# A change to a kernel

A Trainium2 kernel in raw Bass. Each change is traced through the code before it is run; then its result is given, and at the end why.

## The inputs

From the reference program:

~~~python
D_MODEL = 2048
BATCH = 1
SEQ = 128
DEPTH = 1
DEC_BATCH = 1
DEC_SEQ = 512
PAST_LEN = 128
GRID_W = 64
D_RNN = 1024
RNN_BLOCKS = 8
RNN_BS = D_RNN // RNN_BLOCKS
CONV_W = 4
CONV_LEFT = 2
LRU_C = 8.0
N_HEADS = 8
HD = 64
VD = 2 * HD
QK_W = N_HEADS * 2 * HD
ATT_W = N_HEADS * VD
Q_BLOCK = 128
ROPE_BASE = 10000.0
ROPE_AXIS_DIM = HD // 2
N_EXPERTS = 16
D_EXPERT = 1024
EC_FACTOR = 2
EPS = 1e-6
IN_COLS = 2 * D_RNN + 2 * QK_W + ATT_W + 2 * D_MODEL
SPLITS = (D_RNN, 2 * D_RNN, 2 * D_RNN + QK_W, 2 * D_RNN + 2 * QK_W, 2 * D_RNN + 2 * QK_W + ATT_W)
kernel_name = 'hybrid_diffusion_rglru_diffattn_ec'
~~~

The reference program's inputs, by name, type and shape:

~~~text
x_prompt: float32 [1, 128, 2048]
x_sample: float32 [1, 512, 2048]
cache_k: float32 [1, 1, 128, 8, 128]
cache_v: float32 [1, 1, 128, 8, 128]
state_rnn: float32 [1, 1, 2, 1024]
c: float32 [1, 2048]
c_ctx: float32 [2048]
w_mod: float32 [1, 2048, 12288]
b_mod: float32 [1, 12288]
g_pre1: float32 [1, 2048]
g_post1: float32 [1, 2048]
g_pre2: float32 [1, 2048]
g_post2: float32 [1, 2048]
w_in: float32 [1, 2048, 9216]
conv_w: float32 [1, 4, 1024]
conv_b: float32 [1, 1024]
lru_wr: float32 [1, 2, 8, 128, 128]
lru_br: float32 [1, 2, 1024]
lru_wi: float32 [1, 2, 8, 128, 128]
lru_bi: float32 [1, 2, 1024]
lru_lam: float32 [1, 2, 1024]
lam_q1: float32 [1, 64]
lam_k1: float32 [1, 64]
lam_q2: float32 [1, 64]
lam_k2: float32 [1, 64]
g_sub: float32 [1, 128]
w_a_out: float32 [1, 1024, 2048]
w_b_out: float32 [1, 1024, 2048]
w_o: float32 [1, 2048, 2048]
w_router: float32 [1, 2048, 16]
w_e_gate: float32 [1, 16, 2048, 1024]
w_e_up: float32 [1, 16, 2048, 1024]
w_e_down: float32 [1, 16, 1024, 2048]
~~~

## The kernel

This version passes the check below. Parts that the changes do not touch are left out, as marked.

~~~python
from contextlib import ExitStack
import numpy as np
import concourse.bass as bass
from concourse import mybir
F32 = mybir.dt.float32
F32R = mybir.dt.float32r
U32 = mybir.dt.uint32
ALU = mybir.AluOpType
ACT = mybir.ActivationFunctionType
AX = mybir.AxisListType
P = 128
D = 2048
N_LAT, N_CTX = 512, 128
N_TOK = N_LAT + N_CTX
TT = N_TOK // P
HALF = N_TOK // 2
KT = D // P
# ... lines 18 to 23 left out
D_EXP = 1024
# ... lines 25 to 31 left out
NRAW = 4
NHL = 2
INC = 32
NEH = 3
NSLOT = 8
UNITS = 24
QUADS = [8, 2, 8, 8, 4, 8, NE * 6]
# ... lines 39 to 49 stand in the diff
    row, col = (pos // GRID_W).astype(np.float32), (pos % GRID_W).astype(np.float32)
    axis = HD // 2
    inv = (np.float32(10000.0) ** (-np.arange(0, axis, 2, dtype=np.float32) / np.float32(axis))).astype(np.float32)
    ang = np.concatenate([row[:, None] * inv, col[:, None] * inv], axis=-1).astype(np.float32)
# ... lines 54 to 56 left out
class Own:
    def __init__(self, eng, sem):
        self.eng, self.sem, self.n, self.off = eng, sem, 0, 0
    def done(self, ins):
        ins.then_inc(self.sem, 1)
        self.n += 1
    def settle(self):
        self.eng.wait_ge(self.sem, self.n + self.off)
    def enter(self, it, per):
        self.start, self.per, self.off = self.n, per, it * per
    def leave(self, count):
        assert self.n - self.start == self.per, (self.n - self.start, self.per)
        self.n, self.off = self.start + count * self.per, 0
def trunk(nc, a, out_ctx, out_lat, out_k, out_v, out_state):
    ctx = ExitStack()
    with ctx:
        base = -(-nc.sbuf_base // 64) * 64
        top = {"at": base}
        def at(name, shape, dt, offset):
            size = int(np.prod(shape[1:])) * 4
            assert offset % 32 == 0 and offset + size <= nc.sbuf_usable_end, (name, offset, size)
            return nc.alloc_sbuf_tensor_at(name, shape, dt, offset=offset)
# ... lines 79 to 82 left out
        def sem(name):
            return ctx.enter_context(nc.semaphore(name))
        def dram(name, shape):
            return nc.dram_tensor(name, shape, F32).ap()
        UB = D * 4
        raw_at = area(NRAW * UB)
        raw = at("raw", [P, NRAW, D], F32, raw_at)
        split_at = area(NHL * UB)
        w_hi = at("w_hi", [P, NHL, D], F32R, split_at)
        w_lo = at("w_lo", [P, NHL, D], F32R, area(NHL * UB))
# ... lines 93 to 99 left out
        misc = at("misc", [P, 32], F32, area(128))
        stats = at("stats", [P, 64], F32, area(256))
        state_col = at("state_col", [P, 2 * NB], F32, area(64))
        eps_col, lam_col, gsub_col, ones_col = (misc[:, i:i + 1] for i in range(4))
        s0 = top["at"]
        s_end = nc.sbuf_usable_end
        PLACED = {}
        def place(at0, items):
            o, made = at0, {}
            for name, shape, dt in items:
                made[name] = at(name, shape, dt, o)
                PLACED[name] = o
                o += -(-int(np.prod(shape[1:])) * 4 // 64) * 64
            assert o <= s_end, (o, s_end)
            return made
        zT = at("zT", [P, KT, N_TOK], F32, rb)
# ... lines 116 to 137 stand in the diff
                       ("q_in", [P, N_TOK], F32),
                       ("q", [P, N_TOK], F32), ("k", [P, N_TOK], F32),
                       ("k_all", [P, PAST + N_TOK], F32),
                       ("k_past", [P, P], F32), ("k_new", [P, P], F32), ("v", [P, TT + 1, P], F32),
# ... lines 142 to 148 left out
        reg1 = PLACED["probs"]
        L = place(reg1, [(n, [P, N_TOK], F32) for n in
                         ("lr0", "la0", "ld0", "lr1", "la1", "li0", "li1", "ld1")])
        mix = at("mix", [P, KT, N_TOK], F32, s0)
        lg = misc[:, 8:24]
        G = place(s0 + KT * N_TOK * 4, [("gate", [P, 2, 2, N_TOK], F32), ("mix_b", [P, N_TOK], F32)])
        t_out = at("t_out", [P, TT, D], F32, s0)
        late = s0 + TT * UB + 6016
# ... lines 157 to 195 left out
        assert raw2_at + 3 * UB <= rb + KT * N_TOK * 4
# ... lines 197 to 200 left out
        assert PLACED["idx_e"] + 64 <= late, PLACED["idx_e"] - s0 - TT * UB
        state_rows = at("state_rows", [2 * NB, P], F32, rb + UB)
        ps = ctx.enter_context(nc.psum_tensor("ps", [P, 8, 512], F32))
# ... lines 204 to 209 left out
        d_f = dram("d_f", [N_TOK, D])
        raw_loaded = [sem(f"raw_loaded{i}") for i in range(2 * NRAW)]
        mod_loaded = [sem(f"mod_loaded{i}") for i in range(NMOD)]
        hi_ready = sem("hi_ready")
        lo_ready = sem("lo_ready")
# ... lines 215 to 221 stand in the diff
            "sqrt_x", "xn_ready", "x_turned", "xt_act", "xt_dve", "b_loaded", "m_row_ready", "m_stored",
            "zero_stored", "row_act", "mod_used", "mod_hi", "mod_lo", "mod_summed", "rows3_turned", "a1_ready", "tok_hi", "tok_lo",
            "bank_done", "bank_taken", "v_stored", "in_a_done", "in_taken", "in_stored",
            "rope_loaded", "xr_loaded", "lruw_loaded", "gr_loaded", "q_loaded", "k_loaded", "kp_loaded",
# ... lines 226 to 237 left out
            "aff_ready", "affT_done",
            "affT_taken", "top_ready", "topT_done", "wr_loaded",
            "idx_ready", "gathered", "xsT_done", "xs_hi_done", "xs_lo_done", "silu_done", "up_half", "hid_done", "hidT_done",
# ... lines 241 to 247 stand in the diff
                 "y_done": ("x2_ready", TT)}
        for name, (early, _) in LATER.items():
            S[name] = S[early]
        CREDIT = {"mod_used": KT, "m_row_ready": 1, "bank_taken": TT, "v_free": 1, "in_taken": 2, "stage_free": 2,
# ... lines 252 to 256 left out
        def wait(eng, name, value):
            eng.wait_ge(S[name], value + (LATER[name][1] if name in LATER else CREDIT.get(name, 0)))
        def used(n):
            return 2 * n + 2 * NHL
        def half_of(p):
            return slice(p * 1024, (p + 1) * 1024)
        def split_hi(act, quad, j, fine=False):
            quad, j = quad + j // NRAW, j % NRAW
            u = quad * NRAW + j
            act.wait_ge(raw_loaded[j], (quad + 1) * INC)
            for p in range(2 if fine else 1):
                act.wait_ge(halves_used, 2 * u + (p + 1 if fine else 2))
                s = half_of(p) if fine else slice(0, D)
                act.activation(w_hi[:, j % NHL, s], raw[:, j, s], ACT.Copy).then_inc(hi_ready, 1 if fine else 2)
        def split_lo(dve, quad, j, fine=False):
            quad, j = quad + j // NRAW, j % NRAW
            u = quad * NRAW + j
            for p in range(2 if fine else 1):
                dve.wait_ge(hi_ready, 2 * u + (p + 1 if fine else 2))
                s = half_of(p) if fine else slice(0, D)
                dve.tensor_tensor(w_lo[:, j % NHL, s], raw[:, j, s], w_hi[:, j % NHL, s].bitcast(F32),
                                  ALU.subtract).then_inc(lo_ready, 1 if fine else 2)
        def raw_slot(k):
            j = k % NSLOT
            return raw[:, j, :] if j < NRAW else (raw2[:, 1, :], raw2[:, 2, :], raw3[:], raw2[:, 0, :])[j - NRAW]
        def exp_loads(e, k):
            return (Q_EXP * INC if k % NSLOT < NRAW else 0) + (UNITS // NSLOT * e + k // NSLOT + 1) * 16
        def exp_unit(e, k):
            return Q_EXP * NRAW + e * UNITS + k
        def exp_split_hi(act, e, k):
            first = isinstance(e, int) and e == 0 and k < NEH
            act.wait_ge(raw_loaded[k % NSLOT], exp_loads(e, k))
            act.wait_ge(halves_used, used(Q_EXP * NRAW) if first else 2 * exp_unit(e, k))
            act.activation(we_hi[:, k % NEH, :], raw_slot(k), ACT.Copy).then_inc(hi_ready, 2)
        def exp_split_lo(dve, e, k):
            dve.wait_ge(hi_ready, 2 * exp_unit(e, k) + 2)
            TTn = dve.tensor_tensor
            TTn(we_lo[:, k % NEH, :], raw_slot(k), we_hi[:, k % NEH, :].bitcast(F32), ALU.subtract
# ... lines 295 to 308 stand in the diff
            else:
                eng.sem_inc(phase, 1)
            eng.wait_ge(phase, 4 * k)
        def o_banks(ps_, c):
            return (3 * (c % 2), 3) if ps_ == 0 else (2 * (c % 2), 2)
        def o_bank_wait(eng, ps_, c, i):
# ... lines 315 to 317 left out
            else:
                eng.wait_ge(halves_used, used((Q_O + 4 * ps_ + c + 1) * 4))
# ... lines 320 to 331 left out
        def _(sp):
            def load(quad, j, parts):
                sp.wait_ge(lo_ready, 2 * (quad * NRAW + j + 1))
                for dst, src in parts:
                    sp.dma_start(dst, src).then_inc(raw_loaded[j], INC // 2)
# ... lines 337 to 355 left out
            def mod_tiles(g, n):
                for k in range(MOD_FROM[n], MOD_FROM[n] + MOD_TILES[n]):
                    if k >= NMOD:
                        wait(sp, "mod_used", g * KT + k + 1 - NMOD)
# ... lines 360 to 363 left out
                    sp.dma_start(mod_raw[:, k % NMOD, :], w_mod[k * P:(k + 1) * P, (g + 2) * D:(g + 3) * D]
                                 ).then_inc(mod_loaded[k % NMOD], 16)
# ... lines 366 to 379 left out
            sp.wait_ge(halves_used, used(Q_AB * 4))
# ... lines 381 to 415 left out
            def expert(e):
                for k in range(UNITS):
                    u, first = exp_unit(e, k), isinstance(e, int) and k < NSLOT
                    if not first:
                        sp.wait_ge(lo_ready, 2 * u - 6)
                    elif k < NRAW:
                        sp.wait_ge(lo_ready, 2 * u + 2)
                    elif k == 4:
                        sp.wait_ge(halves_used, used(Q_EXP * 4))
# ... lines 425 to 428 left out
                    if k < KT:
                        src = (wg, wu)[k // 8][bass.ds(e * D + k % 8 * 2 * P, 2 * P), :].rearrange(
                            "(p j) f -> p (j f)", j=2)
                    else:
                        src = wd[bass.ds(e * D_EXP + (k - KT) * P, P), :]
                    sp.dma_start(raw_slot(k), src).then_inc(raw_loaded[k % NSLOT], 16)
# ... lines 435 to 437 left out
            for v in range(2):
                sp.wait_ge(lo_ready, 2 * NRAW + 2 * (exp_unit(NE - 1, KT + v) + 1))
                sp.dma_start(G2[:, v, :], row(d_vec[4 + v:5 + v, :])).then_inc(S["g2_loaded"], 16)
        @block.gpsimd
        def _(pool):
            give(pool, "v_free", "stage_free", "g_stage_free", "k_new_free", "o_n_free", "ye_free")
            def plain():
                pool.sem_inc(S["passed"], 1)
# ... lines 446 to 448 left out
            def flat(x):
                return x.rearrange("(r p) -> r p", p=P)
            def heads(x):
                return x.rearrange("t h e -> t (h e)")
            r2 = A["rows2"]
            loads = [(r2[0:32, :], a["conv_w"][0].rearrange("t (b p) -> (t b) p", p=P)),
                     (r2[32:40, :], flat(a["conv_b"][0])),
                     (r2[40:56, :], a["lru_br"][0].rearrange("d (b p) -> (d b) p", p=P)),
                     (r2[56:72, :], a["lru_bi"][0].rearrange("d (b p) -> (d b) p", p=P)),
# ... lines 458 to 463 stand in the diff
                pool.dma_start(dst, src).then_inc(par_loaded, 16)
# ... lines 465 to 475 stand in the diff
                               ).then_inc(S["v_stored"], 16)
                stored("v_stored", c * 32 + 32, "v_free")
            for u in range(32):
# ... lines 479 to 481 left out
                if u % 8 == 7:
                    g = u // 8
                    pool.wait_ge(S["mod_summed"], g + 1)
                    pool.dma_start(m_row2[:], a["b_mod"][0:1, (g + 2) * D:(g + 3) * D].to_broadcast([2, D])
                                   ).then_inc(S["b_loaded"], 16)
                    wait(pool, "m_row_ready", g + 3)
                    pool.dma_start(d_mod[:, (g + 2) * D:(g + 3) * D], m_row2[:]).then_inc(S["m_stored"], 16)
            pool.wait_ge(S["zero_stored"], TT * 16)
            change(pool, 2, False)
            def load_head(h):
# ... lines 492 to 495 left out
                turns = (("k", "k_turn", 24, "k_loaded"), ("q_in", "q_turn", 16, "q_loaded"))
# ... lines 497 to 544 left out
            for i, (g, gain) in enumerate(((4, "g_pre2"), (2, "g_post1"), (5, "g_post2"))):
                for v in range(2):
                    sl = slice(32 * i + 16 * v, 32 * i + 16 * v + 16)
                    pool.dma_start(vec_rows[sl, :], flat(d_mod[v, g * D:(g + 1) * D])).then_inc(S["vrow_loaded"], 16)
                    pool.dma_start(gain_rows[sl, :], flat(a[gain][0])).then_inc(S["vrow_loaded"], 16)
# ... lines 550 to 565 left out
            def x_tile(q):
                t = ORDER[q]
                src = a["x_sample"][0][t * P:(t + 1) * P, :] if t < TT - 1 else a["x_prompt"][0]
                pool.dma_start(x_t[:, q % 2, :], src).then_inc(S[f"xt_loaded{q % 2}"], 16)
            def bcast(x):
                return x.to_broadcast([P, D])
            pool.wait_ge(halves_used, used((Q_O + 4) * 4))
# ... lines 573 to 589 left out
            def gather(e):
                pool.wait_ge(S["idx_ready"], e + 1)
                plain()
# ... lines 593 to 595 left out
            def scatter(e):
                wait(pool, "ye_ready", 2 * e + 2)
                plain()
                pool.indirect_dma_start(d_f, bass.IndirectOffsetOnAxis(T["sidx"][0:CAP, 0:1], 0), E["ye"][0:CAP, :],
                                        None, compute_op=ALU.add).then_inc(S["scattered"], 16)
                stored("scattered", (e + 1) * 16, "ye_free")
            gather(0)
            with pool.Fori(0, NE - 1) as e:
                gather(e + 1)
                scatter(e)
            scatter(NE - 1)
            change(pool, 5, False)
        @block.scalar
        def _(act):
# ... lines 610 to 630 stand in the diff
                act.activation(stats[:, 8 + t:9 + t], stats[:, t:t + 1], ACT.Sqrt, bias=eps_col, scale=1.0 / D
                               ).then_inc(S["sqrt_x"], 1)
            def take_x(t):
                for kq in (0, 2):
                    act.wait_ge(S["x_turned"], 4 * t + kq + 1)
                    act.activation(xT[:, 4 * kq:4 * kq + 4, t * P:(t + 1) * P],
                                   ps[:, 4 + kq, :].rearrange("p (k n) -> p k n", k=4), ACT.Copy
                                   ).then_inc(S["xt_act"], 1)
            def tokens(k):
                for v, s in ((0, slice(0, N_LAT)), (1, slice(N_LAT, N_TOK))):
                    own.done(act.activation(xT[:, k, s], xT[:, k, s], ACT.Identity, scale=A["A1"][:, v, k:k + 1],
# ... lines 642 to 668 stand in the diff
                for k in range(4 * kq, 4 * kq + 4):
                    if k % 8 == 0:
                        act.wait_ge(S["a1_ready"], k // 8 + 1)
                    tokens(k)
                split_hi(act, Q_V, kq + 1)
            act.wait_ge(S["small_dve"], 1)
            act.activation(A["lams"][0:1, 2:4], A["lams"][0:1, 0:2], ACT.Exp).then_inc(S["small_act"], 1)
            act.wait_ge(S["small_dve"], 2)
            act.activation(A["sp_b"][:], A["sp_a"][:], ACT.Exp, scale=-1.0).then_inc(S["small_act"], 1)
            for kq in range(4):
                split_hi(act, Q_V + 1, kq + 1)
            for u in range(32):
                split_hi(act, Q_IN + u // 4, u % 4 + 1)
                act.wait_ge(S["in_a_done"], u + 1)
                wait(act, "stage_free", u - 1)
                act.activation(stage[:, u % 2, 0:HALF], ps[:, 5, 0:HALF], ACT.Copy).then_inc(S["in_taken"], 1)
                act.wait_ge(halves_used, used(u + Q_IN * 4 + 1))
                act.activation(stage[:, u % 2, HALF:N_TOK], ps[:, 6, 0:HALF], ACT.Copy).then_inc(S["in_taken"], 1)
                if u % 8 == 6:
                    wait(act, "mod_used", (u // 8 + 1) * KT)
                    act.activation(acc_hi[:], mod_acc[:], ACT.Copy).then_inc(S["mod_hi"], 1)
            change(act, 2)
            att = C["att"]
            with act.Fori(0, NH) as h:
                def take(j, half):
# ... lines 694 to 696 left out
                    else:
                        act.wait_ge(halves_used, used(h * 4 + Q_GATE * 4 + j + 1))
                    act.activation(C["g_stage"][:, j % 2, half * HALF:(half + 1) * HALF], ps[:, 5 + half, 0:HALF],
                                   ACT.Copy).then_inc(S["gate_taken"], 1)
# ... lines 701 to 715 left out
                def exps(qt):
# ... lines 717 to 721 left out
                    for c in range(2):
                        if qt < TT - 1:
                            dst, src = halves(C["probs"][:, qt % 2, c, :]), ps[:, 2 * c:2 * c + 2, 0:HALF]
                        else:
                            dst, src = C["probs"][:, qt % 2, c, 0:P], ps[:, 2 * c, 0:P]
# ... lines 727 to 729 left out
                def take_T(qt):
# ... lines 731 to 738 left out
                    else:
                        act.activation(C["pT_ctx"][:], ps[:, 4, 0:P], ACT.Copy).then_inc(S["pdT_taken"], 1)
# ... lines 741 to 779 left out
            def branch(k):
# ... lines 781 to 784 left out
                act.activation(hi[:, k, :], zT[:, k, :], ACT.Copy).then_inc(S["split_in_hi"], 1)
# ... lines 786 to 796 left out
            for x, cols in ((hiA, slice(NB_, N_TOK)), (hiB, slice(0, NB_))):
                for k in range(KT):
                    act.activation(x[:, k, :], mix[:, k, cols], ACT.Copy).then_inc(S["split_in_hi"], 1)
# ... lines 800 to 815 left out
            def square(q):
                t = ORDER[q]
                act.wait_ge(S["x2_ready"], q + 1)
                if q >= 2:
                    act.wait_ge(S[f"h2_stored{q % 2}"], q // 2 * 16)
                own.done(act.activation(h2[:, q % 2, :], t_out[:, t, :], ACT.Square, accum_out=stats[:, 48 + t:49 + t]))
                own.settle()
                act.activation(stats[:, 48 + t:49 + t], stats[:, 48 + t:49 + t], ACT.Sqrt, bias=eps_col, scale=1.0 / D
                               ).then_inc(S["x2_sqrt"], 1)
            def take_x2(q, banks):
                dst = x2T[q // 4]
# ... lines 827 to 870 left out
            def take_xs(e, par):
                b = 4 * par
                act.wait_ge(S["xsT_done"], 2 * e + 1)
                act.activation(xs_hi[:, 0:12, :].rearrange("p (b k) n -> p b (k n)", b=2), ps[:, b + 1:b + 3, 0:6 * CAP],
                               ACT.Copy).then_inc(S["xs_hi_done"], 1)
                act.wait_ge(S["xsT_done"], 2 * e + 2)
                act.activation(xs_hi[:, 12:16, :].rearrange("p k n -> p (k n)"), ps[:, b + 3, 0:4 * CAP],
                               ACT.Copy).then_inc(S["xs_hi_done"], 1)
            def expert(e, par, last):
                a_, b_ = 4 * par, 4 - 4 * par
                for k in range(NEH, UNITS + (0 if last else NEH)):
# ... lines 882 to 885 left out
                    if k == 10:
                        act.wait_ge(halves_used, used(exp_unit(e, 8)))
                        act.activation(E["hid"][0:CAP, :].rearrange("p (b n) -> p b n", b=2), ps[0:CAP, a_:a_ + 2, :],
                                       ACT.Silu).then_inc(S["silu_done"], 1)
                    if k == 17:
                        for h in range(2):
                            act.wait_ge(S["hidT_done"], 2 * e + h + 1)
                            act.activation(hid_hi[:, 4 * h:4 * h + 4, :].rearrange("p k n -> p (k n)"),
                                           ps[:, (a_, b_)[h], 0:4 * CAP], ACT.Copy).then_inc(S["hidT_hi"], 1)
                    if k == 19 and not last:
                        take_xs(e + 1, 1 - par)
                act.wait_ge(halves_used, used(exp_unit(e, UNITS)))
# ... lines 898 to 907 left out
            for t in range(TT):
                act.dma_start(Z["f"][:, t, :], d_f[t * P:(t + 1) * P, :]).then_inc(S[f"f_loaded{min(t, 2)}"], 16)
# ... lines 910 to 917 left out
            for t in range(TT):
                wait(act, "y_done", t + 1)
                dst = out_lat[0, t * P:(t + 1) * P, :] if t < TT - 1 else out_ctx[0]
                act.dma_start(dst, Z["f"][:, t, :]).then_inc(S["y_out"], 16)
            wait(act, "state_row", 1)
            act.dma_start(out_state[0, 0].rearrange("d (b p) -> (d b) p", p=P), state_rows[:]
                          ).then_inc(S["state_stored"], 16)
            act.wait_ge(S["y_out"], TT * 16)
            wait(act, "state_stored", 16)
        @block.vector
        def _(dve):
            give(dve, "m_row_ready", "bank_taken", "o_ready", "mix_done", "ye_ready")
            dve.sem_inc(lo_ready, 2 * NRAW)
            own = Own(dve, dve_own)
            TS, TTn, STT = dve.tensor_scalar, dve.tensor_tensor, dve.scalar_tensor_tensor
            dve.memset(eps_col, EPS)
            dve.memset(mean_mat[:], 1.0 / P)
            dve.memset(A["ones_row"][:], 1.0).then_inc(S["const_set"], 1)
            own.done(dve.memset(A["ones2"][:], 0.0))
            own.settle()
            own.done(dve.memset(A["ones2"][:, 0:4:3], 1.0))
# ... lines 939 to 949 stand in the diff
                own.settle()
                TS(A["diag"][:, t % 2, :], ident[:], stats[:, 16 + t:17 + t], None, ALU.mult).then_inc(S["xn_ready"], 1)
            def take_x(t):
                for kq in (1, 3):
                    dve.wait_ge(S["x_turned"], 4 * t + kq + 1)
                    dve.tensor_copy(xT[:, 4 * kq:4 * kq + 4, t * P:(t + 1) * P],
                                    ps[:, 4 + kq, :].rearrange("p (k n) -> p k n", k=4)).then_inc(S["xt_dve"], 1)
            def mod_columns(g, h):
                dve.wait_ge(S["rows3_turned"], 2 * g + h + 1)
# ... lines 959 to 992 stand in the diff
            dve.sem_inc(S["mod_used"], CREDIT["mod_used"])
            leave(dve)
            def take_values(c):
                wait(dve, "v_free", c)
                for t in range(TT):
                    if t < TT - 1:
                        dve.wait_ge(S["bank_done"], c * (TT - 1) + t + 1)
                    else:
                        dve.wait_ge(halves_used, used((Q_V + c + 1) * 4))
                    dve.tensor_copy(v_stage[:, t, :], ps[:, t, :]).then_inc(S["bank_taken"], 1)
            for kq in range(4):
# ... lines 1004 to 1012 stand in the diff
            dve.tensor_reduce(A["lams"][0:1, 0:2], A["lamp"][:], AX.X, ALU.add).then_inc(S["small_dve"], 1)
            dve.wait_ge(S["small_act"], 1)
            own.done(TTn(A["lams"][0:1, 4:5], A["lams"][0:1, 2:3], A["lams"][0:1, 3:4], ALU.subtract))
            own.settle()
            TS(A["lams"][0:1, 5:6], A["lams"][0:1, 4:5], LAM_INIT, None, ALU.add).then_inc(S["lam_val"], 1)
            lam16, sa, sb_, sc_, sd = A["cols2"][:, 72:88], A["sp_a"][:], A["sp_b"][:], A["sp_c"][:], A["sp_d"][:]
# ... lines 1019 to 1022 left out
            own.done(TS(sd, sb_, 2.0, None, ALU.add))
# ... lines 1024 to 1052 left out
            def mod_tile(g, k):
                slot = k % NMOD
                per_group = (KT - slot + NMOD - 1) // NMOD
                dve.wait_ge(mod_loaded[slot], 16 * (g * per_group + k // NMOD + 1))
                if k:
                    own.settle()
                for v in range(2):
                    w, c = mod_raw[:, slot, :], A["sc"][:, v * KT + k:v * KT + k + 1]
                    if k == 0:
                        last = TS(mod_acc[:, v, :], w, c, None, ALU.mult)
                    else:
                        last = STT(mod_acc[:, v, :], w, c, mod_acc[:, v, :], ALU.mult, ALU.add)
                    if v == 0:
                        own.done(last)
                own.settle()
                last.then_inc(S["mod_used"], 1)
                wait(dve, "mod_used", g * KT + k + 1)
# ... lines 1070 to 1078 left out
            def mod_row2(g):
                dve.wait_ge(S["b_loaded"], (g + 1) * 16)
                m = m_row2[:].rearrange("p (b n) -> p b n", b=4)
                TTn(m, ps[0:2, 0:4, :], m, ALU.add).then_inc(S["m_row_ready"], 1)
# ... lines 1083 to 1120 left out
            def head(h, final):
                split_lo(dve, Q_GATE + h, 1)
                dve.wait_ge(S["rope_loaded"], 16)
                def rotate(i, x, turned, loaded, dst):
# ... lines 1125 to 1127 left out
                    dve.tensor_copy(dst[:, N_LAT:], x[:, N_LAT:]).then_inc(S["qk_ready"], 1)
                    dve.wait_ge(S["rot_read"], h * 2 + i + 1)
                    own.settle()
                    TTn(dst[:, 0:N_LAT], x[:, 0:N_LAT], turned[:], ALU.add).then_inc(S["qk_ready"], 1)
# ... lines 1132 to 1137 left out
                def lru_square(d):
# ... lines 1139 to 1142 left out
                    STT(ld, ld, 1.0, lr, ALU.add, ALU.mult).then_inc(S["lru_q"], 1)
# ... lines 1144 to 1174 left out
                def row_max(qt):
                    dve.wait_ge(S["score_done"], h * TT + qt + 1)
                    for c in range(2):
                        src = ps[:, 2 * c:2 * c + 2, 0:HALF] if qt < TT - 1 else ps[:, 2 * c, 0:P]
# ... lines 1179 to 1182 left out
                def differ(qt):
# ... lines 1184 to 1193 left out
                    STT(p1, p1, att[:, 20:21], p2, ALU.mult, ALU.subtract).then_inc(S["pd_ready"], 1)
# ... lines 1195 to 1277 left out
            def first_norm(ps_):
                ts = ((2, 5), (0, 2))[ps_]
                sl = slice(40 + ts[0], 40 + ts[1])
                dve.tensor_reduce(stats[:, sl], stats[:, 16 + 4 * ts[0]:16 + 4 * ts[1]].rearrange("p (t c) -> p t c", c=4),
                                  AX.X, ALU.add).then_inc(S["rs1_sum"], 1)
# ... lines 1283 to 1285 left out
            def residual(q):
# ... lines 1287 to 1291 left out
                STT(x, x, stats[:, 40 + t:41 + t], x_t[:, q % 2, :], ALU.mult, ALU.add).then_inc(S["x2_ready"], 1)
# ... lines 1293 to 1299 left out
            def second_shift(q):
                own.settle()
                TTn(h2[:, q % 2, :], h2[:, q % 2, :], shift[:], ALU.add).then_inc(S["h2_ready"], 1)
# ... lines 1303 to 1343 left out
            def merge_best():
# ... lines 1345 to 1354 left out
                TTn(f, f, idxf_a[:, ::-1], ALU.add).then_inc(S["top_ready"], 1)
# ... lines 1356 to 1405 left out
            def take_xs(e, par):
# ... lines 1407 to 1409 left out
                TTn(lo_, ps[:, b + 1:b + 3, 0:6 * CAP], hi_.bitcast(F32), ALU.subtract).then_inc(S["xs_lo_done"], 1)
                dve.wait_ge(S["xs_hi_done"], 2 * e + 2)
                hi_, lo_ = (x[:, 12:16, :].rearrange("p k n -> p (k n)") for x in (xs_hi, xs_lo))
                TTn(lo_, ps[:, b + 3, 0:4 * CAP], hi_.bitcast(F32), ALU.subtract).then_inc(S["xs_lo_done"], 1)
            def expert(e, par, last):
                a_, b_ = 4 * par, 4 - 4 * par
                for k in range(NEH, UNITS + (0 if last else NEH)):
# ... lines 1417 to 1420 left out
                    if k == 17:
                        dve.wait_ge(S["silu_done"], e + 1)
                        for h in range(2):
                            if h == 0:
                                dve.wait_ge(S["up_half"], e + 1)
                            else:
                                dve.wait_ge(halves_used, used(exp_unit(e, KT)))
# ... lines 1428 to 1448 left out
                dve.wait_ge(halves_used, used(exp_unit(e, UNITS)))
# ... lines 1450 to 1461 left out
            for t in range(TT):
# ... lines 1463 to 1466 left out
                own.done(STT(f, f, stats[:, 16 + t:17 + t], G2[:, int(t == TT - 1), :], ALU.mult, ALU.mult))
                own.settle()
                TTn(f, f, t_out[:, t, :], ALU.add).then_inc(S["y_done"], 1)
            wait(dve, "state_turned", 1)
            dve.tensor_copy(state_rows[:], ps[0:16, 0, 0:P]).then_inc(S["state_row"], 1)
        @block.tensor
        def _(pe):
# ... lines 1474 to 1481 stand in the diff
                    if t:
                        pe.wait_ge(S[("xt_act", "xt_dve")[kq % 2]], 2 * (t - 1) + kq // 2 + 1)
                    for k in range(4 * kq, 4 * kq + 4):
# ... lines 1485 to 1499 stand in the diff
                    else:
                        pe.wait_ge(S["row_act"], g + 1)
                    for k in range(8):
                        last = turn(ps[:, 4 + 2 * h, 4 * k:4 * k + 4], A[f"m_row{g}"][:, (8 * h + k) * P:(8 * h + k + 1) * P], 4)
# ... lines 1504 to 1522 stand in the diff
                    unit_wait(pe, quad, kq)
                    for kk in range(4):
                        k = 4 * kq + kk
                        tok_wait(k)
                        s = slice(kk * 512, (kk + 1) * 512)
                        for t in range(TT):
                            if k == 0:
                                first_bank_free(t)
                            ts = slice(t * P, (t + 1) * P)
                            last = three(pe, ps[:, t, :], hi[:, k, ts], lo[:, k, ts], w_hi[:, kq % 2, s],
                                         w_lo[:, kq % 2, s], k == 0, k == KT - 1)
                            if k == KT - 1 and t < TT - 1:
                                last.then_inc(out_sem, 1)
                    last.then_inc(halves_used, 2)
            for c in range(2):
                wide(Q_V + c, c, lambda t: wait(pe, "bank_taken", c * TT + t + 1 - TT), S["bank_done"],
# ... lines 1539 to 1551 left out
            def sum_mod(g):
                pe.wait_ge(S["mod_lo"], (g + 1) * 2)
                wait(pe, "m_row_ready", g + 2)
# ... lines 1555 to 1561 left out
            pe.wait_ge(S["const_set"], 2)
            with pe.Fori(0, 4) as g:
                for n in range(8):
                    unit_wait(pe, Q_IN + g * 2 + n // 4, n % 4)
                    for half in range(2):
                        wait(pe, "in_taken", (g * 8 + n) * 2 + half - 1)
                        last = unit_piece(n % 4, half, range(KT), 5 + half)
                        last.then_inc(*((S["in_a_done"], 1) if half == 0 else (halves_used, 2)))
# ... lines 1570 to 1573 left out
            def head(h, steps):
                def keys():
# ... lines 1576 to 1579 left out
                    turn(ps[:, 7, 0:P], C["k"][:, N_LAT:]).then_inc(S["kt_done"], 1)
# ... lines 1581 to 1638 left out
                for piece in range(32):
# ... lines 1640 to 1645 left out
                    if part == 3:
                        last.then_inc(*((S["gate_a_done"], 1) if half == 0 else (halves_used, 2)))
# ... lines 1648 to 1656 left out
            with pe.Fori(0, 4) as i:
                for j in range(4):
                    unit_wait(pe, Q_AB + i, j)
                    wait(pe, "mix_done", i * 4 + j - 1)
                    for br in range(2):
# ... lines 1662 to 1672 left out
                        last.then_inc(*((S["ab_a"], 1) if br == 0 else (halves_used, 2)))
            leave(pe)
            wait(pe, "mix_done", KT)
            def o_unit(ps_, c, kq):
# ... lines 1677 to 1693 left out
                last.then_inc(halves_used, 2)
# ... lines 1695 to 1826 left out
~~~

## The check

Each version is built for the chip and then run in the instruction-level simulator with its race detector on. The run must end, and the outputs must be finite and agree with the reference within bounds. A version can fail by a data race, a semaphore race, a deadlock, NaN or inf, wrong values, a read of memory that it has not written, or a refusal by the build. The simulator fills memory that was never written with NaN and refuses most reads of bytes that still belong to an earlier tile.

## Change 1, to the kernel above

~~~diff
--- before.py
+++ after.py
@@ -39,11 +39,15 @@
 Q_MOD, Q_V, Q_IN, Q_GATE, Q_AB, Q_O, Q_EXP = (sum(QUADS[:i]) for i in range(7))
 CW, CB, BR, BI, LAM_, H0, NEG = 0, 4, 5, 7, 9, 11, 13
 NPRM = 15
-N_PAR = 11
+N_PAR = 13
 PER_HEAD = 44
 NMOD = 3
 MOD_TILES = (3, 3, 3, 3, 2, 2, 0, 0)
 MOD_FROM = [sum(MOD_TILES[:n]) for n in range(8)]
+X_LOAD = (1, 4, 8, 13, 17)
+X_SQUARE = (6, 11, 16, 22, 26)
+X_DIAG = (7, 12, 17, 23, 27)
+X_TAKE = (10, 15, 20, 26, 30)
 ORDER = (4, 2, 3, 0, 1)
 def rope_tables():
     pos = np.arange(N_LAT)
@@ -116,22 +120,23 @@
         x_in = at("x_in", [P, TT, D], F32, ra)
         xT = at("xT", [P, KT, N_TOK], F32, rb)
         A = place(s0, [("m_row0", [4, D], F32), ("m_row1", [4, D], F32), ("junk0", [P, D], F32),
-                       ("zero", [P, D], F32), ("rows1", [80, P], F32), ("rows2", [105, P], F32),
-                       ("cols1", [P, 80], F32), ("cols2", [P, 105], F32),
+                       ("zero", [P, D], F32), ("rows1", [32, P], F32), ("rows2", [105, P], F32),
+                       ("rows3", [48, P], F32), ("cols1", [P, 32], F32), ("cols_b", [P, 48], F32), ("cols2", [P, 105], F32),
                        ("cols3", [P, 64], F32), ("sc", [P, 32], F32), ("lamv", [1, 4, 64], F32),
                        ("lamp", [1, 2, 64], F32), ("lams", [1, 8], F32), ("ones_row", [1, P], F32),
                        ("sp_a", [P, 16], F32), ("sp_b", [P, 16], F32), ("sp_c", [P, 16], F32),
                        ("sp_d", [P, 16], F32), ("A1", [P, 2, KT], F32), ("ones2", [P, 4], F32)])
-        A["diag"] = at("diag", [P, 2, P], F32, s0 + 50048 + 256)
-        c_hl = at("c_hl", [P, KT, 4], F32R, s0 + 50048)
         sel = at("sel", [P, 2, 2], F32R, PLACED["ones2"] + 64)
         mod_at = PLACED["ones2"] + 128
         mod_raw = at("mod_raw", [P, NMOD, D], F32, mod_at)
+        w3_hi, w3_lo = at("w3_hi", [P, D], F32R, mod_at), at("w3_lo", [P, D], F32R, mod_at + UB)
+        c_hl = at("c_hl", [P, KT, 4], F32R, mod_at + 2 * UB)
+        A["diag"] = at("diag", [P, 2, P], F32, mod_at + 2 * UB + 256)
         mod_acc = at("mod_acc", [P, 2, D], F32, s0 + 15360)
         acc_hi = at("acc_hi", [P, 2, D], F32R, mod_at)
         acc_lo = [at("acc_lo0", [P, D], F32R, mod_at + 2 * UB), at("acc_lo1", [P, D], F32R, s0)]
         m_row2 = at("m_row2", [2, D], F32, s0)
-        assert s0 + 15360 + 2 * UB <= PLACED["rows1"] and PLACED["ones2"] + 64 <= s0 + 50048
+        assert s0 + 15360 + 2 * UB <= PLACED["rows1"] and mod_at + NMOD * UB <= s_end
         v_stage = at("v_stage", [P, TT, 512], F32, s0)
         stage = at("stage", [P, 2, N_TOK], F32, s0 + TT * 512 * 4)
         C = place(s0, [("rope", [P, 2, N_LAT], F32), ("k_turn", [P, N_LAT], F32), ("q_turn", [P, N_LAT], F32),
@@ -215,7 +220,7 @@
         halves_used = sem("halves_used")
         phase = sem("phase")
         pool_own, dve_own, act_own = sem("pool_own"), sem("dve_own"), sem("act_own")
-        par_loaded, x_lat_loaded, x_ctx_loaded = sem("par_loaded"), sem("x_lat_loaded"), sem("x_ctx_loaded")
+        par_loaded, x_loaded = sem("par_loaded"), [sem("x_loaded0"), sem("x_loaded1")]
         S = {n: sem(n) for n in (
             "const_set", "c_loaded", "rows_turned", "cols_ready", "c_act", "c_ready", "small_dve", "small_act",
             "lam_val", "lam_spread",
@@ -241,7 +246,7 @@
             "hidT_hi", "hidT_lo", "val_set", "ye_ready", "scattered", "g2_loaded",
             "f_loaded0", "f_loaded1", "f_loaded2", "y_out", "passed", "v_free",
             "stage_free", "g_stage_free", "k_new_free", "o_n_free", "ye_free")}
-        LATER = {"state_turned": ("rows_turned", 2), "state_row": ("cols_ready", 2), "state_stored": ("c_loaded", 80),
+        LATER = {"state_turned": ("rows_turned", 2), "state_row": ("cols_ready", 1), "state_stored": ("c_loaded", 48),
                  "rrows_turned": ("rows3_turned", 4), "bias_in": ("lam_val", 1), "bias_out": ("lam_spread", 1),
                  "swr_ready": ("a1_ready", 2), "o_squared": ("o_sq", NH), "rcols_ready": ("prm_set", NH),
                  "rs1_sum": ("small_dve", 2), "rs1_sqrt": ("small_act", 2), "f_sqrt": ("sqrt_x", TT),
@@ -295,14 +300,19 @@
                 ).then_inc(lo_ready, 2)
         def unit_wait(pe, quad, j):
             pe.wait_ge(lo_ready, 2 * NRAW + 2 * (quad * NRAW + j + 1))
-        def by_halves(pe, u, slot, out, c, start, stop):
+        def mod_w(m):
+            return ((w_hi[:, 0, :], w_lo[:, 0, :]), (w_hi[:, 1, :], w_lo[:, 1, :]), (w3_hi[:], w3_lo[:]))[m % 3]
+        def tile_hi(act, m):
+            act.wait_ge(raw_loaded[m % NRAW], (m // NRAW + 1) * INC)
             for p in range(2):
-                pe.wait_ge(lo_ready, 2 * NRAW + 2 * u + p + 1)
-                for n in (2 * p, 2 * p + 1):
-                    s = slice(n * 512, (n + 1) * 512)
-                    pe.matmul(out[:, n, :], c, w_lo[:, slot, s], start=start, stop=False)
-                    last = pe.matmul(out[:, n, :], c, w_hi[:, slot, s], start=False, stop=stop)
-                last.then_inc(halves_used, 1)
+                if 2 * m + p > 1:
+                    act.wait_ge(halves_used, 2 * m + p - 1)
+                act.activation(mod_w(m)[0][:, half_of(p)], raw[:, m % NRAW, half_of(p)], ACT.Copy).then_inc(hi_ready, 1)
+        def tile_lo(dve, m):
+            for p in range(2):
+                dve.wait_ge(hi_ready, 2 * m + p + 1)
+                dve.tensor_tensor(mod_w(m)[1][:, half_of(p)], raw[:, m % NRAW, half_of(p)],
+                                  mod_w(m)[0][:, half_of(p)].bitcast(F32), ALU.subtract).then_inc(lo_ready, 1)
         def change(eng, k, drained=True):
             if drained:
                 eng.drain().then_inc(phase, 1)
@@ -458,6 +468,7 @@
                      (r2[72:88, :], a["lru_lam"][0].rearrange("d (b p) -> (d b) p", p=P)),
                      (r2[88:104, :], a["state_rnn"][0, 0].rearrange("d (b p) -> (d b) p", p=P)),
                      (r2[104:105, :], a["g_sub"])]
+            loads += [(A["rows3"][0:16, :], flat(a["g_pre1"][0])), (A["rows3"][16:48, :], flat(a["b_mod"][0, 0:2 * D]))]
             loads += [(A["lamv"][0:1, i, :], a[n]) for i, n in enumerate(("lam_q1", "lam_q2", "lam_k1", "lam_k2"))]
             assert len(loads) == N_PAR
             for dst, src in loads:
@@ -465,11 +476,11 @@
             pool.memset(A["zero"][:], 0.0).then_inc(pool_own, 1)
             pool.wait_ge(pool_own, 1)
             leave(pool)
-            for t in range(TT):
-                pool.dma_start(d_f[t * P:(t + 1) * P, :], A["zero"][:]).then_inc(S["zero_stored"], 16)
-            with pool.Fori(0, 2) as c:
+            for c in range(2):
                 wait(pool, "bank_taken", TT * (c + 1))
-                plain()
+                if c == 0:
+                    for t in range(TT):
+                        pool.dma_start(d_f[t * P:(t + 1) * P, :], A["zero"][:]).then_inc(S["zero_stored"], 16)
                 pool.dma_start(d_v[:, bass.ds(c * 512, 512)].rearrange("(t p) n -> p t n", p=P), v_stage[:]
                                ).then_inc(S["v_stored"], 16)
                 pool.dma_start(heads(out_v[0, 0])[:, bass.ds(c * 512, 512)], v_stage[:, TT - 1, :]
@@ -610,21 +621,18 @@
             give(act, "in_taken", "gate_taken", "pdT_taken")
             own = Own(act, act_own)
             r1 = A["rows1"]
-            for dst, src in ((r1[0:16, :], a["c"][0]), (r1[16:32, :], a["c_ctx"]), (r1[32:48, :], a["g_pre1"][0]),
-                             (r1[48:80, :], a["b_mod"][0, 0:2 * D])):
+            for dst, src in ((r1[0:16, :], a["c"][0]), (r1[16:32, :], a["c_ctx"])):
                 act.dma_start(dst, src.rearrange("(r p) -> r p", p=P)).then_inc(S["c_loaded"], 16)
             act.dma_start(ident[:], a["ident"]).then_inc(S["c_loaded"], 16)
-            split_hi(act, Q_MOD, 0)
+            act.wait_ge(S["const_set"], 1)
+            act.activation(misc[:, 4:5], eps_col, ACT.Silu)
             act.wait_ge(S["cols_ready"], 1)
-            act.activation(A["sc"][:], A["cols1"][:, 0:32], ACT.Silu).then_inc(S["c_act"], 1)
+            act.activation(A["sc"][:], A["cols1"][:], ACT.Silu).then_inc(S["c_act"], 1)
             act.wait_ge(S["c_act"], 1)
             act.activation(c_hl[:, :, 0:2], A["sc"][:].rearrange("p (v k) -> p k v", v=2), ACT.Copy).then_inc(S["c_act"], 1)
+            tile_hi(act, 0)
             def square(t):
-                if t == 0:
-                    act.wait_ge(x_lat_loaded, (TT - 1) * 16)
-                    act.wait_ge(S["const_set"], 1)
-                if t == TT - 1:
-                    act.wait_ge(x_ctx_loaded, 16)
+                act.wait_ge(x_loaded[t % 2], (t // 2 + 1) * 16)
                 own.settle()
                 own.done(act.activation(A["junk0"][:], x_in[:, t, :], ACT.Square, accum_out=stats[:, t:t + 1]))
                 own.settle()
@@ -642,27 +650,25 @@
                                             bias=A["cols3"][:, 32 * v + k:32 * v + k + 1]))
                 own.settle()
                 act.activation(hi[:, k, :], xT[:, k, :], ACT.Copy).then_inc(S["tok_hi"], 1)
-            for k in range(KT):
-                split_hi(act, Q_MOD, k + 1, fine=True)
-                if k >= 4 and k % 2 == 0 and (k - 4) // 2 < TT:
-                    t = (k - 4) // 2
-                    if t < TT - 1:
-                        act.dma_start(x_in[:, t, :], a["x_sample"][0][t * P:(t + 1) * P, :]).then_inc(x_lat_loaded, 16)
-                    else:
-                        act.dma_start(x_in[:, t, :], a["x_prompt"][0]).then_inc(x_ctx_loaded, 16)
             def mod_half(g):
                 act.wait_ge(halves_used, used((Q_MOD + g * 4 + 4) * 4))
-                b = 6 - 4 * g
-                act.activation(A[f"m_row{g}"][:, 1024:2048].rearrange("p (b n) -> p b n", b=2), ps[0:4, b:b + 2, :], ACT.Copy
+                act.activation(A[f"m_row{g}"][:, 1024:2048].rearrange("p (b n) -> p b n", b=2), ps[0:4, 2:4, :], ACT.Copy
                                ).then_inc(S["row_act"], 1)
-            for k in range(KT):
-                split_hi(act, Q_MOD + 4, k + 1, fine=True)
-                if k == 0:
+            for m in range(1, 2 * KT + 1):
+                if m < 2 * KT:
+                    tile_hi(act, m)
+                else:
+                    split_hi(act, Q_V, 0, fine=True)
+                if m in X_LOAD:
+                    t = X_LOAD.index(m)
+                    src = a["x_sample"][0][t * P:(t + 1) * P, :] if t < TT - 1 else a["x_prompt"][0]
+                    act.dma_start(x_in[:, t, :], src).then_inc(x_loaded[t % 2], 16)
+                if m == KT:
                     mod_half(0)
-                if k % 3 == 0 and k < 3 * TT:
-                    square(k // 3)
-                if k % 3 == 0 and k:
-                    take_x(k // 3 - 1)
+                if m in X_SQUARE:
+                    square(X_SQUARE.index(m))
+                if m in X_TAKE:
+                    take_x(X_TAKE.index(m))
             mod_half(1)
             leave(act)
             for kq in range(4):
@@ -939,11 +945,11 @@
             own.settle()
             dve.tensor_copy(sel[:], A["ones2"][:].rearrange("p (v m) -> p v m", v=2)).then_inc(S["const_set"], 1)
             dve.wait_ge(S["rows_turned"], 1)
-            dve.tensor_copy(A["cols1"][:], ps[:, 7, 0:80]).then_inc(S["cols_ready"], 1)
+            dve.tensor_copy(A["cols1"][:], ps[:, 7, 0:32]).then_inc(S["cols_ready"], 1)
             dve.wait_ge(S["c_act"], 2)
             TTn(c_hl[:, :, 2:4], A["sc"][:].rearrange("p (v k) -> p k v", v=2), c_hl[:, :, 0:2].bitcast(F32), ALU.subtract
                 ).then_inc(S["c_ready"], 1)
-            split_lo(dve, Q_MOD, 0)
+            tile_lo(dve, 0)
             def norm_diagonal(t):
                 dve.wait_ge(S["sqrt_x"], t + 1)
                 own.done(dve.reciprocal(stats[:, 16 + t:17 + t], stats[:, 8 + t:9 + t]))
@@ -959,34 +965,39 @@
                 r = ps[:, 4 + 2 * h, 0:32].rearrange("p (k r) -> p r k", r=4)
                 n = 16 * g + 8 * h
                 dst = A["cols3"][:].rearrange("p (v n) -> p v n", v=2)[:, :, n:n + 8]
-                own.done(TTn(dst, r[:, 0:2, :], A["cols1"][:, None, 48 + n:56 + n].to_broadcast([P, 2, 8]), ALU.add))
+                own.done(TTn(dst, r[:, 0:2, :], A["cols_b"][:, None, 16 + n:24 + n].to_broadcast([P, 2, 8]), ALU.add))
                 own.settle()
                 own.done(TTn(dst, r[:, 2:4, :], dst, ALU.add))
                 if g:
                     own.settle()
-                    STT(A["A1"][:, :, 8 * h:8 * h + 8], dst, 1.0, A["cols1"][:, None, 32 + 8 * h:40 + 8 * h].to_broadcast([P, 2, 8]),
+                    STT(A["A1"][:, :, 8 * h:8 * h + 8], dst, 1.0, A["cols_b"][:, None, 8 * h:8 * h + 8].to_broadcast([P, 2, 8]),
                         ALU.add, ALU.mult).then_inc(S["a1_ready"], 1)
             def tokens(k):
                 dve.wait_ge(S["tok_hi"], k + 1)
                 TTn(lo[:, k, :], xT[:, k, :], hi[:, k, :].bitcast(F32), ALU.subtract).then_inc(S["tok_lo"], 1)
             def mod_half(g):
                 dve.wait_ge(halves_used, used((Q_MOD + g * 4 + 4) * 4) - 1)
-                b = 4 - 4 * g
-                dve.tensor_copy(A[f"m_row{g}"][:, 0:1024].rearrange("p (b n) -> p b n", b=2), ps[0:4, b:b + 2, :]
+                dve.tensor_copy(A[f"m_row{g}"][:, 0:1024].rearrange("p (b n) -> p b n", b=2), ps[0:4, 0:2, :]
                                 ).then_inc(S["m_row_ready"], 1)
-            for k in range(KT):
-                split_lo(dve, Q_MOD, k + 1, fine=True)
-            for k in range(KT):
-                split_lo(dve, Q_MOD + 4, k + 1, fine=True)
-                if k == 0:
+            for m in range(1, 2 * KT + 1):
+                if m < 2 * KT:
+                    tile_lo(dve, m)
+                else:
+                    split_lo(dve, Q_V, 0, fine=True)
+                if m == 6:
+                    dve.wait_ge(S["rows_turned"], 2)
+                    own.done(dve.tensor_copy(A["cols_b"][:], ps[:, 4, 0:48]))
+                    own.done(dve.tensor_copy(A["cols2"][:], ps[:, 5, 0:105]))
+                    own.settle()
+                if m == KT:
                     mod_half(0)
-                if k == 1:
+                if m == X_DIAG[3]:
                     mod_columns(0, 0)
                     mod_columns(0, 1)
-                if k % 3 == 1 and k < 3 * TT:
-                    norm_diagonal(k // 3)
-                if k % 3 == 0 and k:
-                    take_x(k // 3 - 1)
+                if m in X_DIAG:
+                    norm_diagonal(X_DIAG.index(m))
+                if m in X_TAKE:
+                    take_x(X_TAKE.index(m))
             mod_half(1)
             mod_columns(1, 0)
             mod_columns(1, 1)
@@ -1004,9 +1015,6 @@
                 for k in range(4 * kq, 4 * kq + 4):
                     tokens(k)
                 split_lo(dve, Q_V, kq + 1)
-            dve.wait_ge(S["rows_turned"], 2)
-            dve.tensor_copy(A["cols2"][:], ps[:, 5, 0:105]).then_inc(S["cols_ready"], 1)
-            dve.wait_ge(S["cols_ready"], 2)
             dve.wait_ge(par_loaded, N_PAR * 16)
             own.done(TTn(A["lamp"][:], A["lamv"][:, 0:2, :], A["lamv"][:, 2:4, :], ALU.mult))
             own.settle()
@@ -1474,8 +1482,8 @@
             pe.sem_inc(halves_used, 2 * NHL)
             def turn(out, in_, n=P):
                 return pe.transpose(out, in_, ident[0:n, 0:n])
-            pe.wait_ge(S["c_loaded"], 80)
-            turn(ps[:, 7, 0:80], A["rows1"][:], 80).then_inc(S["rows_turned"], 1)
+            pe.wait_ge(S["c_loaded"], 48)
+            turn(ps[:, 7, 0:32], A["rows1"][:], 32).then_inc(S["rows_turned"], 1)
             def turn_x(t):
                 pe.wait_ge(S["xn_ready"], t + 1)
                 for kq in range(4):
@@ -1485,15 +1493,21 @@
                         last = pe.matmul(ps[:, 4 + kq, (k % 4) * P:(k % 4 + 1) * P], x_in[:, t, k * P:(k + 1) * P],
                                          A["diag"][:, t % 2, :], start=True, stop=True)
                     last.then_inc(S["x_turned"], 1)
-            def mod_group(g, after=()):
-                b = 4 - 4 * g
-                for k in range(KT):
-                    by_halves(pe, Q_MOD * NRAW + g * KT + k, k % 2, ps[0:4, b:b + 4, :], c_hl[:, k, :], k == 0, k == KT - 1)
-                    if k in after:
-                        after[k]()
+            def mod_tile(m):
+                w = mod_w(m)
+                for p in range(2):
+                    pe.wait_ge(lo_ready, 2 * NRAW + 2 * m + p + 1)
+                    if m == KT and p == 0:
+                        wait(pe, "m_row_ready", 1)
+                    if m == KT and p == 1:
+                        pe.wait_ge(S["row_act"], 1)
+                    for n in (2 * p, 2 * p + 1):
+                        s = slice(n * 512, (n + 1) * 512)
+                        pe.matmul(ps[0:4, n, :], c_hl[:, m % KT, :], w[1][:, s], start=(m % KT == 0), stop=False)
+                        last = pe.matmul(ps[0:4, n, :], c_hl[:, m % KT, :], w[0][:, s], start=False, stop=(m % KT == KT - 1))
+                    last.then_inc(halves_used, 1)
             def turn_rows(g):
-                if g:
-                    pe.wait_ge(S["xt_act"], 2 * TT)
+                pe.wait_ge(S["xt_act"], (6, 2 * TT)[g])
                 for h in range(2):
                     if h == 0:
                         wait(pe, "m_row_ready", g + 1)
@@ -1504,19 +1518,22 @@
                     last.then_inc(S["rows3_turned"], 1)
             def turn_parameters():
                 pe.wait_ge(par_loaded, N_PAR * 16)
-                pe.wait_ge(S["xt_dve"], 2 * TT)
+                turn(ps[:, 4, 0:48], A["rows3"][:], 48)
                 turn(ps[:, 5, 0:105], A["rows2"][:], 105).then_inc(S["rows_turned"], 1)
             def spread_lambda():
                 pe.wait_ge(S["lam_val"], 1)
                 pe.matmul(ps[:, 7, 0:1], A["ones_row"][:], A["lams"][0:1, 5:6], start=True, stop=True
                           ).then_inc(S["lam_spread"], 1)
             pe.wait_ge(S["c_ready"], 1)
-            mod_group(0)
-            turns = {3 * t + 2: (lambda t=t: turn_x(t)) for t in range(TT)}
-            turns[1] = lambda: turn_rows(0)
-            mod_group(1, turns)
+            for m in range(2 * KT):
+                mod_tile(m)
+                if m == 3:
+                    turn_parameters()
+                if m in X_DIAG:
+                    turn_x(X_DIAG.index(m))
+                if m == X_TAKE[2]:
+                    turn_rows(0)
             turn_rows(1)
-            turn_parameters()
             leave(pe)
             def wide(quad, c, first_bank_free, out_sem, tok_wait):
                 for kq in range(4):
~~~

### Trace

1. Hunks in order.
   - Constants: `N_PAR` 11 to 13, and the schedules `X_LOAD`, `X_SQUARE`, `X_DIAG`, `X_TAKE`.
   - Placement: `rows1` cut to 32 rows, new `rows3` and `cols_b`. `w3_hi`, `w3_lo`, `c_hl` and `diag` move over `mod_raw`.
   - Semaphores: `x_loaded` is a pair, and `LATER` has new totals.
   - `mod_w`, `tile_hi`, `tile_lo` give a ring of three weight buffers.
   - Pool: two more parameter loads, and the zero stores move into an unrolled c loop.
   - Act: fewer `c_loaded` loads, an early Silu on `misc[:, 4:5]`, one loop over m.
   - DVE: `cols_b` and `cols2` copied at m = 6, one loop.
   - PE: both mod groups in banks 0-3, parameters turned after tile 3, x turns at `X_DIAG`.

2. Placement in bytes from s0. Four 8192-byte rows end at 32768. The three row tensors end at 34304, cols1 at 34432, cols_b at 34624, cols2 at 35072, cols3 at 35328, sc at 35456, lamv at 36480, lamp at 36992, lams at 37056, ones_row at 37568, the sp tiles at 37824 and A1 at 37952. So ones2 is at 37952, sel at 38016 and mod_at at 38080, a multiple of 32. `w3_hi` is 38080-46272 and `w3_lo` 46272-54464. `c_hl` takes 256 bytes from 54464, `diag` 1024 from 54720. None overlap. The region ends at 62656 against 62144 before. `s_end - s0` cannot be formed because areas are left out, and growth is 512 bytes. A small build risk stays.

3. Is a weight buffer overwritten early? `halves_used` starts at 4. Tile m reuses the buffer of m-3, whose half p is finished at 4 + 2(m-3) + p + 1 = 2m + p - 1, exactly the wait in `tile_hi`. For m=2, p=1 that is 4, met by the initial increment. For m=3, p=0 it is 5, tile 0's first half. For m=31 it is 61 and 62, tile 28. `tile_lo` follows through `hi_ready` 2m+p+1.

4. Handover to `split_hi(act, Q_V, 0, fine=True)`: u = 32, slot 0, waits 65 and 66, the halves of unit 30. 30 % 3 = 0, so tile 30 is that buffer's last user. Unit 33, slot 1, waits 68, which covers tile 31, and 31 % 3 = 1. The ring and the pair agree at this point.

5. Raw slots: tile m waits `raw_loaded[m % 4]` for (m//4+1)*32, the same value as the old quad form. `lo_ready` still rises 2 per unit, so sp's `load` wait keeps its meaning.

6. Banks 0-3 between groups. DVE `mod_half(0)` waits used(16)-1 = 35, tile 15's first half, and copies banks 0,1. Act waits 36 and copies banks 2,3. At m=16 PE waits `m_row_ready` before p=0 and `row_act` 1 before p=1. Could this lock? DVE runs `tile_lo(16)` before `mod_half(0)`, and `tile_hi(16)` needs only 31 and 32, so both proceed. Each bank opens with start on the lo product of tile 0 or 16. The Trainium skill's PSUM page says first_mm clears the bits of a whole bank and quadrant; x turns use banks 4-7, so they cannot disturb the open sums.

7. Parameters: 7 loads into rows2, 2 into rows3 and 4 into lamv make 13. g_pre1 gives 16 rows, b_mod 32, filling 48. After tile 3 PE writes bank 4 columns 0-47, then bank 5; the increment sits on the second transpose, and the skill has matmuls completing in program order. DVE at m=6 waits `rows_turned` 2, copies both and settles. PE's next write of bank 4 is `turn_x(0)` after `xn_ready` 1, which DVE raises at m=7. Closed by that order.

8. Does the smaller column layout still index properly? b_mod sits at cols_b 16..47, read at 16+n for n = 0, 8, 16, 24; g_pre1 at 8h..8h+8. cols1 holds 32 columns and sc reads all. `cols_b` is settled at m=6, before its first read at m=23.

9. x loads. Semaphore 0 serves t = 0, 2, 4, semaphore 1 serves t = 1, 3. Load 0 at m=1 is waited for at m=6 before load 2 is issued at 8. Load 1 (m=4) is waited for at 11 before load 3 at 13. Load 2 is waited for at 16 before load 4 at 17. The DMA page warns about two transfers in flight sharing a semaphore; no pair is in flight here.

10. The x chain, first trip: act squares at 6, DVE builds diag at 7, PE turns after tile 7, both take at 10. Act reaching m=10 needs halves 19 and 20, tile 7, which PE issued before `turn_x(0)`. Middle: diag slot 0 is rewritten at m=17; DVE's `take_x(0)` at 10 waited for `x_turned` 4, so PE had read it. Slots for t=3 and t=4 are covered by takes at 15 and 20. Last: `turn_x(4)` after tile 27 waits for `xt_act` 7 and 8 and `xt_dve` 7 and 8, from takes at 26; final takes at 30 need tile 27 only. No cycle.

11. `turn_rows(0)` after tile 20 writes banks 4 and 6. `xt_act` 6 says act has taken t = 0..2 from those banks. Act at m=20 needs tile 17, already passed. DVE at 23 reads both banks in `mod_columns`, then `norm_diagonal(3)` settles before `xn_ready` 4, so `turn_x(3)` cannot overwrite them early. `turn_rows(1)` waits for `xt_act` 10 and the second rows.

12. Totals: `c_loaded` 3 × 16 = 48, `cols_ready` 1, `rows_turned` 2; `LATER` matches. The removed `cols_ready` 2 wait guarded cols2 on DVE, now settled at m=6. Any other use of those values in left-out lines is unseen.

13. The early Silu waits `const_set` 1, after the `eps_col` memset, and writes a column outside 0-3 and 8-23. Its result is not used in the printed code.

14. Zero stores now begin after `bank_taken` 5. Could `mod_acc` (15360-31744) overwrite `zero` (24576-32768) first? The DVE wait before `mod_tile` is left out. The stores still precede the v store on the Pool queue, but that order alone completes nothing. PE and DVE need nothing from the zero stores to finish c=0 in the printed lines. The unrolled loop keeps `v_stored` values 32 and 64; the two lost `passed` increments have no printed waiter.

15. `mod_raw` slot 0 now lies over `w3_hi`. Loading unit 39 needs lo of unit 35, whose hi needs PE to have finished unit 33, past every mod tile. The exact sp call before the first mod tile is left out, but it belongs to the later Q_IN work.

16. Weighing: no fault is certain or shown. Remaining risks are 512 bytes of space, and hidden waits around `zero` and `mod_raw`. The riskiest new access is the write into the three-buffer ring, closed by `act.wait_ge(halves_used, 2 * m + p - 1)`. A pass is the forecast.

Verdict before the run: it passes the check (chance of passing: 85 in 100).

### Result

The version passed the check. It also gave the right result on a Trainium2 chip.

## Why change 1 passed

A near version failed with a semaphore race:

~~~text
SemaphoreRace: Activation (I-2094) waits for semaphore $119 x_lat_loaded >= 16, which can be met by Activation (I-2066) (incremented it to 16) and also by Activation (I-2082) (incremented it to 32): on hardware the wait may pass after either.
~~~

From that version to this one:

~~~diff
--- before.py
+++ after.py
@@ -221,5 +221,5 @@
         phase = sem("phase")
         pool_own, dve_own, act_own = sem("pool_own"), sem("dve_own"), sem("act_own")
-        par_loaded, x_lat_loaded, x_ctx_loaded = sem("par_loaded"), sem("x_lat_loaded"), sem("x_ctx_loaded")
+        par_loaded, x_loaded = sem("par_loaded"), [sem("x_loaded0"), sem("x_loaded1")]
         S = {n: sem(n) for n in (
             "const_set", "c_loaded", "rows_turned", "cols_ready", "c_act", "c_ready", "small_dve", "small_act",
@@ -633,5 +633,5 @@
             tile_hi(act, 0)
             def square(t):
-                act.wait_ge(*((x_lat_loaded, (t + 1) * 16) if t < TT - 1 else (x_ctx_loaded, 16)))
+                act.wait_ge(x_loaded[t % 2], (t // 2 + 1) * 16)
                 own.settle()
                 own.done(act.activation(A["junk0"][:], x_in[:, t, :], ACT.Square, accum_out=stats[:, t:t + 1]))
@@ -662,8 +662,6 @@
                 if m in X_LOAD:
                     t = X_LOAD.index(m)
-                    if t < TT - 1:
-                        act.dma_start(x_in[:, t, :], a["x_sample"][0][t * P:(t + 1) * P, :]).then_inc(x_lat_loaded, 16)
-                    else:
-                        act.dma_start(x_in[:, t, :], a["x_prompt"][0]).then_inc(x_ctx_loaded, 16)
+                    src = a["x_sample"][0][t * P:(t + 1) * P, :] if t < TT - 1 else a["x_prompt"][0]
+                    act.dma_start(x_in[:, t, :], src).then_inc(x_loaded[t % 2], 16)
                 if m == KT:
                     mod_half(0)
~~~

The easiest place to break was the completion count of the x tiles. The loads no longer all precede the first square: `X_LOAD = (1, 4, 8, 13, 17)` interleaves with `X_SQUARE = (6, 11, 16, 22, 26)`. When `square(0)` waits at m=6, the loads of t=0 and t=1 have both been issued.

The near version put both on `x_lat_loaded` and waited for 16. The message names that wait (I-2094) and the two increments that could meet it, to 16 (I-2066) and to 32 (I-2082). The rule is the message's. The Trainium skill's DMA page gives the chip side: two DMAs in flight on one semaphore can fill each other's count.

Here `.then_inc(x_loaded[t % 2], 16)` and `act.wait_ge(x_loaded[t % 2], (t // 2 + 1) * 16)` alternate semaphores. Semaphore 0 takes t=0, 2, 4 at m=1, 8, 17, with waits for 16, 32, 48 at m=6, 16, 26. Semaphore 1 takes t=1, 3 at m=4, 13, with waits for 16 and 32 at m=11, 22. Each load's wait comes before the next load on its semaphore.

The kernel before the change waited once for the full total, `(TT - 1) * 16` = 64, with `x_ctx_loaded` apart, so no partial count was tested.

The trace in hindsight. Step 9 decided it: it names both semaphores, runs the issue and wait points, and finds no shared count in flight, the place where the near version failed. The layout sums, ring waits (61 and 62 for m=31) and parameter count of 13 recount as stated. The build settles step 2's doubt about 512 more bytes. The check found no fault in step 14's overlap of `zero` and `mod_acc` or in step 15's `mod_raw`; both rested partly on left-out waits, which stay unseen. Step 12 also left uses in unprinted lines open, and the run met no fault there.

To carry over. When DMA loads that shared one final total are spread among their consumers, list for each semaphore the issue and wait points. A wait for a partial count needs every later load on that semaphore to be ordered after it, or after the increments that it counts.
